# A change to a kernel

A Trainium2 kernel in raw Bass. Each change is traced through the code before it is run; then its result is given, and at the end why.

## The inputs

From the reference program:

~~~python
D_MODEL = 1024
BATCH = 1
SEQ = 256
DEPTH = 2
EPS = 1e-6
BLOCK_Q = 128
D_FF = 2816
GLA_HEADS = 4
GLA_DK = 64
GLA_DV = 128
GLA_GATE_RANK = 16
GLA_GATE_NORMALIZER = 16.0
GLA_CHUNK = 64
FOX_HEADS = 8
FOX_DH = 64
DSA_HEADS = 16
DSA_DH = 64
DSA_LATENT = 256
IDX_HEADS = 8
IDX_DIM = 64
TOPK_MAX = 256
T5_BUCKETS = 32
T5_MAX_DIST = 128
N_EVEN = (DEPTH + 1) // 2
N_ODD = DEPTH // 2
EVEN_SIZES = (GLA_HEADS * GLA_DK, GLA_HEADS * GLA_DK, GLA_HEADS * GLA_DV, GLA_HEADS * GLA_DV, GLA_GATE_RANK,
              FOX_HEADS * FOX_DH, FOX_HEADS * FOX_DH, FOX_HEADS * FOX_DH, FOX_HEADS)
ODD_SIZES = (DSA_HEADS * DSA_DH, DSA_LATENT, IDX_HEADS * IDX_DIM, IDX_DIM, IDX_HEADS)
D_IN_EVEN = sum(EVEN_SIZES)
D_IN_ODD = sum(ODD_SIZES)
EVEN_SPLITS = tuple(int(v) for v in np.cumsum(EVEN_SIZES)[:-1])
ODD_SPLITS = tuple(int(v) for v in np.cumsum(ODD_SIZES)[:-1])
D_MIX_EVEN = GLA_HEADS * GLA_DV + FOX_HEADS * FOX_DH
D_MIX_ODD = DSA_HEADS * DSA_DH
N_HEADS = 8
def setup_inputs(seed=0):
    out = dict(first_inputs(seed))
    for name, value in second_inputs(seed + 1).items():
        if name != "x":
            out[name + "_2"] = value
    return out
def setup_inputs(seed=0):
    import zlib
    import numpy as np
    out = dict(_drawn_inputs(seed))
    spreads = {}
    factors = {'gla_b_gate': 5.069,
     'gla_norm_g': 3.243,
     'mla_kv_norm_g': 8.0,
     'final_norm_g': 2.691,
     'conv_dw_b_2': 7.91,
     'conv_ln_g_2': 26.032,
     'conv_ln_b_2': 24.769}
    for name, (base, spread) in spreads.items():
        noise = np.random.default_rng([zlib.crc32(name.encode()), seed]).standard_normal(out[name].shape)
        drawn = base * np.exp(spread * noise) if base else spread * noise
        out[name] = __import__('jax').numpy.asarray(drawn.astype(out[name].dtype))
    for name, factor in factors.items():
        out[name] = (out[name] * factor).astype(out[name].dtype)
    return out
~~~

## The kernel

This version passes the check below. Parts that the changes do not touch are left out, as marked.

~~~python
import math
from contextlib import ExitStack
import numpy as np
import concourse.bass as bass
from concourse import mybir
ALU = mybir.AluOpType
ACT = mybir.ActivationFunctionType
F32 = mybir.dt.float32
F32R = mybir.dt.float32r
I32 = mybir.dt.int32
P = 128
T = 256
TB = T // P
D = 1024
KT = D // P
# ... lines 16 to 31 left out
CT = CW // P
# ... lines 33 to 36 left out
BIAS_COLS = 384
# ... lines 38 to 40 left out
DOWN = {"ffn": (8, 8, 6), "sq": (8, 8, 8, 8)}
FF_TILES = FF // P
FF2_TILES = FF2 // P
# ... lines 44 to 52 left out
def constants():
# ... lines 54 to 58 left out
    freq = np.zeros((P, 1), np.float32)
    turn = np.zeros((P, P), np.float32)
# ... lines 61 to 66 left out
def tiles(w):
# ... lines 68 to 76 left out
    for n, row, at in VECTORS:
# ... lines 78 to 96 left out
def weight_chunks(a):
    def columns(w, starts, width=256):
        return [tiles(w)[:, :, at:at + width] for at in starts]
# ... lines 100 to 110 left out
    ffn = [feed_forward("ffn", a["ffn_w_in"][i // 2, i % 2], a["ffn_w_out"][i // 2, i % 2]) for i in range(4)]
# ... lines 112 to 124 left out
class Signal:
    def __init__(self, sem):
        self.sem, self.first, self.times, self.total = sem, {}, {}, 0
    def plan(self, stage, times):
        self.first[stage], self.times[stage] = self.total, times
        self.total += times
    def at(self, stage, n=None):
        return self.first[stage] + (self.times[stage] if n is None else n)
def shifted(value, turn, per_turn):
    return value if turn is None else turn * per_turn + value
def build(nc, A, out, upto=None):
# ... lines 136 to 138 left out
    def signal(name):
        return Signal(ctx.enter_context(nc.semaphore(name)))
    STAGES = [("rms", "rms0"), ("ffn", "ffn0"), ("rms", "rms1"), ("even", "even"), ("rms", "rms2"), ("ffn", "ffn1"),
# ... lines 142 to 146 left out
    if upto is not None:
        STAGES = STAGES[:[s for _, s in STAGES].index(upto) + 1]
    KIND = {s: k for k, s in STAGES}
    CHUNKS_OF = {"ffn": 2 * FF_STEPS + 4 * len(DOWN["ffn"]), "sq": FF2_STEPS + 4 * len(DOWN["sq"]), "even": 16, "odd": 11, "mix": 26}
    base, n_chunks = {}, 0
    for kind, s in STAGES:
# ... lines 153 to 158 left out
    xn = sb("xn", [P, KT, T])
# ... lines 160 to 166 left out
    ones = sb("ones", [P, P])
# ... lines 168 to 186 left out
    class Carver:
        def __init__(self, at=0):
            self.at = at
        def take(self, size, pattern=None, **sizes):
            v = arena[:, self.at:self.at + size]
            self.at += size
            assert self.at <= ARENA, self.at
            return v.rearrange(pattern, **sizes) if pattern else v
    TWO = ("p (f t) -> p f t", {"f": 2})
# ... lines 196 to 198 left out
    cosT, sinT, ang, turns, red, posi = (even_const[:, n * T:(n + 1) * T] for n in range(6))
    part_turns, posi = posi, posi.bitcast(I32)
    turn, freq = even_const[:, 6 * T:6 * T + P], even_const[:, 6 * T + P:6 * T + P + 1]
# ... lines 202 to 224 left out
    osq, oroot, orstd = Carver(at_z).take(4 * T), Carver(at_e).take(4 * T), Carver(at_k).take(4 * T)
    c = Carver(ARENA - ATT)
    ns, pr, pt = (c.take(4 * 384, "p (b k) -> p b k", b=4) for _ in range(3))
    c = Carver(7 * 512)
# ... lines 229 to 234 left out
    m = Carver(at_w)
    bm, dm = m.take(4 * 384, "p (b k) -> p b k", b=4), m.take(384)
    assert m.at <= c.at
    wuv = c.take(2 * D, "p (l n) -> p l n", l=2)
# ... lines 239 to 244 stand in the diff
    sc = c.take(384)
    m8 = c.take(TB * 8, "p (b n) -> p b n", b=TB)
    c = Carver(ARENA - 7 * 384)
# ... lines 248 to 250 left out
    c = Carver()
# ... lines 252 to 259 left out
    assert c.at <= FF2_TILES * 2 * T
    psum = ctx.enter_context(nc.psum_tensor("bank", [P, 8, 512], F32))
    bank = [psum[:, i, :] for i in range(8)]
    STAT = 6
    RSTD, LATE = bank[STAT][:, T:2 * T], bank[7][:, 0:T]
    LATE_COLS, SQUARE_COLS = bank[STAT][:, 0:TB], bank[STAT][:, TB:2 * TB]
# ... lines 266 to 270 left out
    chunk_used = signal("chunk_used")
    x_loaded = [signal(f"x_loaded{q}") for q in range(4)]
    vec_loaded = signal("vec_loaded")
    const_made = signal("const_made")
    x_ready = signal("x_ready")
    sq_made = signal("sq_made")
# ... lines 277 to 282 stand in the diff
    dsq_made = signal("dsq_made")
    var_made = signal("var_made")
    inv_made = signal("inv_made")
# ... lines 286 to 288 left out
    xh_made = signal("xh_made")
    xl_made = signal("xl_made")
    right_out = signal("right_out")
# ... lines 292 to 297 stand in the diff
    hl_made = signal("hl_made")
    proj_out = signal("proj_out")
    wsm_loaded = signal("wsm_loaded")
# ... lines 301 to 320 left out
    rope_loaded = signal("rope_loaded")
# ... lines 322 to 343 left out
    x_of, xstage, heads_of = {}, "in", {}
    for kind, s in STAGES:
        x_of[s] = xstage
# ... lines 347 to 352 stand in the diff
                xl_made.plan(s, KT)
            else:
                x_ready.plan(s, KT)
                xstage = s
        if kind == "even":
            proj_out.plan(s, 12)
            xh_made.plan(s, 1 + 4)
            xl_made.plan(s, 1 + 4)
            x_ready.plan(s, 4)
            xstage = s
            heads_of[s] = 8
        if kind == "odd":
            proj_out.plan(s, 7)
            xh_made.plan(s, 8)
            xl_made.plan(s, 8)
            x_ready.plan(s, 4)
            xstage = s
            heads_of[s] = 16
        if kind == "mod":
            for g in (xn_made, xh_made, xl_made):
                g.plan(s, KT)
        if kind == "mix":
            heads_of[s] = 8
            proj_out.plan(s, 18)
            glu_made.plan(s, 1)
            conv_made.plan(s, CONV_K * 2)
            for g, n in ((rope_pe, 4), (rope_dve, 4), (ao_made, 4), (cln_pe, 2), (cln_act, 3 + CT), (cln_dve, 1 + CT),
                         (xh_made, 1 + 2 + 4), (xl_made, 1 + 2 + 4), (merged, 4), (y_out, 4), (x_ready, 4)):
# ... lines 381 to 387 stand in the diff
            xstage = s
        if kind == "sq":
            y_out.plan(s, KT)
        if s in heads_of:
            for g in (score_made, ns_made, p_made, pn_made, pt_made, pt_out, pv_made):
                g.plan(s, heads_of[s])
        if kind in ("ffn", "sq"):
            steps = FF_STEPS if kind == "ffn" else FF2_STEPS
            right_out.plan(s, steps * (2 if kind == "ffn" else 1))
            if kind == "ffn":
                b_made.plan(s, steps)
# ... lines 399 to 404 stand in the diff
    def xr(stage, k):
        src = x_of[stage]
        return x_ready.at(src, k + 1 if x_ready.times[src] == KT else k // 2 + 1)
# ... lines 408 to 413 left out
    G_PE = {n: i + 1 for i, n in enumerate(["z", "G", "kt", "A", "kv", "o", "ostat"])}
    G_ACT = {n: i + 1 for i, n in enumerate(["glow", "z", "lnz", "lnf", "gs", "decays", "keT", "osq", "oroot"])}
    G_DVE = {n: i + 1 for i, n in enumerate(["fz", "zabs", "fabs", "gk", "fsum", "decayed", "A", "state", "o"])}
    EVEN = ["small", 0, "z", 1, "gk", 2, "G", 3, "decay", 4, 5, "kt", 6, "A", 7, "kv", 8, "o", 9, "norm", 10, 11, "halves"]
# ... lines 418 to 449 left out
    NEXT = {s: n for (_, s), (_, n) in zip(STAGES, STAGES[1:])}
# ... lines 451 to 490 left out
    def _(sp):
        for q in range(4):
            sp.dma_start(x[:, 2 * q:2 * q + 2, :], A["x"][:, 2 * q:2 * q + 2, :]).then_inc(x_loaded[q].sem, 16)
            if q == 0:
                sp.dma_start(vecT[:, :, :], A["vectors"]).then_inc(vec_loaded.sem, 16)
        def sp_small():
            sp.wait_ge(const_made.sem, N_CONST)
            sp.dma_start(wsm[:, :, 0:40], A["even_small"]).then_inc(wsm_loaded.sem, 16)
            sp.dma_start(wgate[0:16, :], A["gla_w_gate"][0]).then_inc(wsm_loaded.sem, 16)
            sp.dma_start(bgate[0:1, :], A["gla_b_gate"]).then_inc(wsm_loaded.sem, 16)
            sp.dma_start(bfox[32:40, :], A["fox_b_f"].rearrange("a h -> h a")).then_inc(wsm_loaded.sem, 16)
        def load(c, source=None, turn=None, per_turn=0):
            if c >= RING:
                sp.wait_ge(lo_made.sem, shifted(c - RING + 1, turn, per_turn))
            if turn is None:
                sp.dma_start(raw[:, c % RING, wide(c)], A["chunks"][c, :, wide(c)]).then_inc(loaded[c % RING].sem, 16)
            else:
                sp.dma_start(raw[:, c % RING, :], A["chunks"][bass.ds(source, 1), :, :].rearrange("o p n -> (o p) n")).then_inc(loaded[c % RING].sem, 16)
        def sp_ffn(s):
            n_in, steps = ffn_chunks(s)
            c0 = base[s]
            def load_ada(n, slot, times):
                l, first = ADA_OF[s]
                if times is not None:
                    sp.wait_ge(ada_summed.sem, times)
                sp.dma_start(ada_raw[:, slot, :], A["ada"][bass.ds(n + (24 * l + first), 1), :, :].rearrange("o p n -> (o p) n")).then_inc(ada_loaded[slot].sem, 16)
            def step(i, st, turn):
# ... lines 518 to 520 left out
                if s == "ffn0" and st == 0:
                    sp.dma_start(csil[:, :], A["c_2"].broadcast_to((P, D))).then_inc(c_loaded.sem, 16)
                    sp_small()
                if s not in ADA_OF:
                    return
                if st == 1:
                    if s != "ffn0":
                        sp.wait_ge(x_ready.sem, x_ready.at(x_of[s]))
                    load_ada(0, 0, None)
                if turn is not None and st == 2:
                    load_ada(turn * 2 + 1, 1, shifted(ada_summed.at(s, 0), turn, 2))
                if turn is not None and st == 4:
                    load_ada(turn * 2 + 2, 0, shifted(ada_summed.at(s, 1), turn, 2))
                if st in (8, 9):
                    load_ada(st - 3, (st - 3) % 2, ada_summed.at(s, st - 4))
            steps_of(sp, s, step)
            for g, j, c, k, n in down_chunks(s):
                load(c)
                d = len(DOWN["ffn"]) * g + j
                if s in ADA_OF and d in ADA_FETCH:
                    n = ADA_FETCH[d]
                    load_ada(n, n % 2, ada_summed.at(s, n - 1))
            if s == "ffn1":
                for dst, src in ((posi, A["positions_2"].broadcast_to((P, T))),
                                 (freq, A["rope_freq"]), (turn, A["rope_turn"])):
                    sp.dma_start(dst, src).then_inc(rope_loaded.sem, 16)
        def sp_even(s):
            for n in range(16):
                load(base[s] + n)
        def sp_odd_small():
            sp.wait_ge(x_ready.sem, x_ready.at("even"))
            sp.dma_start(wsm[:, :, :], A["odd_small"]).then_inc(wsm_loaded.sem, 16)
        def sp_odd(s):
            for n in range(7):
                load(base[s] + n)
                if n == 2:
                    sp.wait_ge(x_ready.sem, x_ready.at("ffn2"))
                    sp.dma_start(wukT, A["w_uk"]).then_inc(wuk_loaded.sem, 16)
                if n == 3:
                    sp.dma_start(wuv, A["w_uv"]).then_inc(wuv_loaded.sem, 16)
                if n == 4:
                    sp.wait_ge(ada_summed.sem, ada_summed.at("ffn2"))
                    src = bass.AP(A["bias_rows"].tensor, 0, [[1, P], [BIAS_COLS, 16], [1, T]])
                    sp.dma_start(bias8, src).then_inc(bias_loaded.sem, 16)
# ... lines 565 to 569 left out
        for kind, s in STAGES:
# ... lines 571 to 580 left out
        for k in range(KT):
            sp.wait_ge(x_ready.sem, x_ready.at(xstage, k + 1))
            sp.dma_start(out[:, k, :], x[:, k, :]).then_inc(stored.sem, 16)
        sp.wait_ge(stored.sem, 16 * KT)
    @block.gpsimd
    def _(pool):
        made = [0]
        def const(ins):
            made[0] += 1
            ins.then_inc(const_made.sem, 1)
# ... lines 591 to 605 left out
        for at in (0, 256):
# ... lines 607 to 612 left out
        def pool_odd(s):
            pool.wait_ge(bias_scaled.sem, 1)
            pool.wait_ge(mla_dve.sem, M_DVE["mask"])
            for h in range(heads_of[s]):
# ... lines 617 to 619 left out
                pool.tensor_tensor(bm[:, h % 4, P:384], bias8[:, h, ::-1], dm[:, P:384], ALU.add).then_inc(bm_made.sem, 1)
        def link(ins):
            n_step[0] += 1
            ins.then_inc(pool_step.sem, 1)
            pool.wait_ge(pool_step.sem, n_step[0])
        n_step = [0]
        def pool_rope():
            pool.wait_ge(rope_loaded.sem, 16 * 3)
            link(pool.tensor_copy(turns, posi))
            link(pool.tensor_scalar(ang, turns, freq, None, ALU.mult))
            for i in range(2):
                link(pool.tensor_scalar(turns, ang, 1 / (2 * math.pi), 0.25 * i, ALU.mult, ALU.add))
                link(pool.tensor_scalar(turns, turns, ROUND, ROUND, ALU.add, ALU.subtract))
                if i == 1:
                    pool.wait_ge(rope_made.sem, 2)
                src = ang
                for part in TWO_PI:
                    link(pool.tensor_scalar(part_turns, turns, part, None, ALU.mult))
                    link(pool.tensor_tensor(red, src, part_turns, ALU.subtract))
                    src = red
                link(pool.tensor_scalar(red, red, 0.5 * math.pi * i, PI_BELOW, ALU.add, ALU.min))
                pool.tensor_scalar(red, red, -PI_BELOW, None, ALU.max).then_inc(rope_made.sem, 1)
        def pool_mix(s):
            l, acc, first = int(s[3:]), cacc[:, 2:4, :], n_step[0]
            pool.wait_ge(glu_made.sem, glu_made.at(s))
            for ct in (2, 3):
                pool.tensor_scalar(cacc[:, ct, :], hpad[:, ct, 0:T], vec(2 + l, ct), vec(1, V_DWB + 4 * l + ct), ALU.mult,
                                   ALU.add).then_inc(pool_step.sem, 1)
            with pool.Fori(0, (CONV_K - 1) // 2) as g:
                for b in range(2):
                    w = vecT[:, 2 + l, bass.ds(g * (2 * CT) + ((1 + b) * CT + 2), 2)].unsqueeze(2).broadcast_to((P, 2, T))
                    pool.tensor_tensor(ptmp[:, b, :, :], hpad[:, 2:4, bass.ds(g * 2 + (1 + b), T)], w, ALU.mult).then_inc(pool_step.sem, 1)
                    pool.wait_ge(pool_step.sem, g * 4 + (first + 3 + 2 * b))
# ... lines 653 to 659 stand in the diff
                pool_mix(s)
            if s == "ffn1":
                pool_rope()
    @block.tensor
    def _(pe):
# ... lines 665 to 668 left out
        def tile_of(c, k, m, n):
            at = slice(k * n + m * P, k * n + (m + 1) * P)
            return wh[:, c % RING, at], wl[:, c % RING, at]
# ... lines 672 to 690 stand in the diff
            per = n_in * STEP_BODY
            def pair(o, k, hi_w, lo_w, halves, start, stop):
                pe.matmul(o[:, 0:T], lo_w, halves[:, 0, :], start=start, stop=False, skip_group_check=True)
                return pe.matmul(o.rearrange("p (h t) -> p h t", h=2), hi_w, halves, start=False, stop=stop, skip_group_check=True)
            def up(c, st, turn, first):
                pe.wait_ge(lo_made.sem, shifted(c + 1, turn, per))
                tiles = [(k, f) for k in range(KT) for f in range(2)] if c == c0 else [(k, f) for f in range(2) for k in range(KT)]
                for k, f in tiles:
# ... lines 699 to 701 left out
                last.then_inc(chunk_used.sem, 1)
# ... lines 703 to 716 left out
            for g, j, c, k0, n in down_chunks(s):
# ... lines 718 to 720 left out
                if g >= 2 and j == 0:
                    pe.wait_ge(x_ready.sem, x_ready.at(s, 2 * (g - 1)))
                for m in range(2):
# ... lines 724 to 734 stand in the diff
                pe.wait_ge(xl_made.sem, xl_made.at(moving, k + 1))
                for m in range(2):
                    last = three(bank[2][:, m * T:(m + 1) * T], *tile_of(c, k, m, T), xh[:, k, :], xl[:, k, :],
                                 start=(k == 0 and m == 0), stop=(k == KT - 1), skip_group_check=True)
            last.then_inc(chunk_used.sem, 1)
        def pe_chunk(s, n, c, tokens_out):
# ... lines 741 to 753 left out
            last.then_inc(chunk_used.sem, 1)
        def ready(s, k):
            return {"mix": 3 + 1 + k // 2, "even": 1 + max(0, k - 3), "odd": k + 1}[KIND[s]]
        def pe_out(s, c0):
            pe.wait_ge(lo_made.sem, c0 + 2)
            if KIND[s] == "mix":
                pe.wait_ge(merged.sem, merged.at(s, 2))
            for ks in (range(0, 4), range(4, KT)):
                for j in range(2):
                    for m in range(2):
                        for k in ks:
                            pe.wait_ge(xl_made.sem, xl_made.at(s, ready(s, k)))
                            last = three(bank[2 + j][:, m * T:(m + 1) * T], *tile_of(c0 + j, k, m, T), xh[:, k, :], xl[:, k, :],
                                         start=(k == 0 and m == 0), stop=(k == KT - 1), skip_group_check=True)
                    if ks[0] > 0:
                        last.then_inc(chunk_used.sem, 1)
            for j in range(2, 4):
                c = c0 + j
                pe.wait_ge(lo_made.sem, c + 1)
                if j >= 2:
                    if KIND[s] == "mix":
                        pe.wait_ge(y_out.sem, y_out.at(s, j - 1))
                    else:
# ... lines 777 to 783 stand in the diff
                last.then_inc(chunk_used.sem, 1)
        def pe_attention(s, meanwhile=None):
            H = heads_of[s]
# ... lines 787 to 868 left out
        def pe_even(s, moving):
# ... lines 870 to 904 left out
            def chunk_states():
                pe.wait_ge(gla_dve.sem, G_DVE["A"])
# ... lines 907 to 1002 left out
        def pe_mix(s, moving):
# ... lines 1004 to 1026 left out
            for ct in range(CT):
                last = pe.matmul(bank[6][:, 0:T], ones[:, :], cacc[:, ct, :], start=(ct == 0), stop=(ct == CT - 1))
            last.then_inc(cln_pe.sem, 1)
            pe.wait_ge(proj_out.sem, proj_out.at(s))
            for n in range(4):
                c, first = c0 + 18 + n, (0, 4, 2, 6)[n]
                if n == 1:
                    pe.wait_ge(cln_act.sem, cln_act.at(s, 2))
                    for ct in range(CT):
                        last = pe.matmul(bank[7][:, 0:T], ones[:, :], ctmp[:, ct, :], start=(ct == 0), stop=(ct == CT - 1))
# ... lines 1037 to 1045 left out
                last.then_inc(chunk_used.sem, 1)
            pe_out(s, c0 + 22)
        def pe_ln(s):
            def columns(at, src, k, start, stop):
                for b in range(TB):
# ... lines 1051 to 1068 stand in the diff
                last = pe.matmul(RSTD[:, b * P:(b + 1) * P], col[:, 2, b:b + 1].broadcast_to((P, P)), ident[:, :], start=True, stop=True)
            last.then_inc(spread.sem, 1)
        pe_setup()
        moving = None
        for (_, before), (kind, s) in zip([(None, None)] + STAGES, STAGES):
            if kind == "rms":
                pe_rms(s)
                moving = s
            if kind in ("ffn", "sq"):
# ... lines 1078 to 1086 left out
            if kind == "ln":
                pe_ln(s)
    @block.scalar
    def _(act):
        def hi(c, turn=None, per_turn=0):
# ... lines 1092 to 1094 left out
            if c >= RING:
                act.wait_ge(chunk_used.sem, shifted(c - RING + 1, turn, per_turn))
            at = wide(c) if turn is None else slice(0, CHUNK)
            act.activation(wh[:, c % RING, at], raw[:, c % RING, at], ACT.Copy).then_inc(hi_made.sem, 1)
        def act_squares(s, tiles):
            for k in tiles:
                if s == "rms0":
                    act.wait_ge(x_loaded[k // 2].sem, 16)
                else:
                    act.wait_ge(x_ready.sem, xr(s, k))
                act.activation(xn[:, k, :], x[:, k, :], ACT.Square).then_inc(sq_made.sem, 1)
        def fetch(func):
            act.activation(early[:, :], epsc[:, 0:1], func)
        def act_rms(s):
# ... lines 1109 to 1113 left out
            act.wait_ge(stat_made.sem, stat_made.at(s))
            act.activation(root[:, :], bank[STAT][:, 0:T], ACT.Sqrt, scale=1.0 / D, bias=epsc[:, 0:1]).then_inc(root_made.sem, 1)
# ... lines 1116 to 1119 left out
            for k in range(KT):
                act.wait_ge(xn_made.sem, xn_made.at(s, k + 1))
                act.activation(xh[:, k, :], xn[:, k, :], ACT.Copy).then_inc(xh_made.sem, 1)
# ... lines 1123 to 1125 left out
        def act_ffn(s):
# ... lines 1127 to 1129 left out
            def step(i, st, turn):
                c = c0 + n_in * st
                mine = slice(2 * i, 2 * i + 2) if turn is None else bass.ds(i * 2, 2)
                if n_in == 1:
                    act.wait_ge(chunk_used.sem, shifted(c + 1, turn, per))
# ... lines 1135 to 1139 left out
                    if st == 1:
                        act_ln_bias(x_of[s])
                    return
                act.wait_ge(chunk_used.sem, shifted(c + 1, turn, per))
# ... lines 1144 to 1147 left out
                act.wait_ge(chunk_used.sem, shifted(c + 2, turn, per))
# ... lines 1149 to 1153 left out
                    act.wait_ge(c_loaded.sem, 16)
                    act.activation(csil[:, :], csil[:, :], ACT.Silu).then_inc(ada_summed.sem, 1)
            steps_of(act, s, step)
# ... lines 1157 to 1164 stand in the diff
                        act.activation(qy[:, k % 4, :], bank[2 * (g % 2) + m][:, 0:T], ACT.Identity,
                                       scale=ada(int(s[2:]), 5, k, 1)).then_inc(y_out.sem, 1)
                if g >= 1 and j == 0 and KIND[NEXT[s]] == "rms":
                    act_squares(NEXT[s], range(2 * g - 2, 2 * g))
                if c < last:
                    hi(c + RING)
                if KIND[s] == "sq" and (g, j) == (3, 1):
                    act_early_mean(NEXT[s])
                if KIND[s] == "sq" and (g, j) == (3, 2):
                    for q in range(3):
                        act_square(NEXT[s], q)
                if s == "ffn2" and (g, j) == (0, 1):
                    act_rope()
        n_step = [0]
        def link(ins):
            n_step[0] += 1
            ins.then_inc(act_step.sem, 1)
            act.wait_ge(act_step.sem, n_step[0])
        def act_chunk(s, n, c, func=ACT.Copy, pj=pj):
            act.wait_ge(chunk_used.sem, c + 1)
# ... lines 1185 to 1239 left out
        def act_even(s):
            c0 = base[s]
            act.wait_ge(ada_summed.sem, ada_summed.at("ffn0"))
            def small():
                act.wait_ge(small_made.sem, 1)
                act.activation(glow[0:16, :], bank[STAT][0:16, 0:T], ACT.Copy).then_inc(gla_act.sem, 1)
# ... lines 1246 to 1279 left out
            def halves():
                act.wait_ge(chunk_used.sem, c0 + 12)
# ... lines 1282 to 1293 left out
        def act_odd(s):
            c0 = base[s]
            act.wait_ge(ada_summed.sem, ada_summed.at("ffn2"))
# ... lines 1297 to 1333 left out
        def act_rope():
            for dst, at in ((sinT, 1), (cosT, 3)):
                act.wait_ge(rope_made.sem, at)
                act.activation(dst, red, ACT.Sin).then_inc(rope_made.sem, 1)
        def act_mod(s, before):
            i = MODS.index(s)
            act.wait_ge(fold_made.sem, i // 2 + 1)
            for k in range(KT):
                act.wait_ge(xn_made.sem, xn_made.at(s, k + 1))
                act.activation(xh[:, k, :], xn[:, k, :], ACT.Identity, bias=fold[:, i, 1, k:k + 1]).then_inc(xh_made.sem, 1)
# ... lines 1344 to 1346 left out
        def act_ln_bias(s):
# ... lines 1348 to 1350 left out
            for k in range(KT):
                act.wait_ge(ln_made.sem, ln_made.at(s, k + 1))
                act.activation(x[:, k, :], x[:, k, :], ACT.Identity, bias=vec(0, b + KT * l + k)).then_inc(x_ready.sem, 1)
        def act_mix(s):
# ... lines 1355 to 1379 left out
            for i in range(4):
# ... lines 1381 to 1383 left out
                act.activation(xh[:, 2 * i:2 * i + 2, :], xn[:, 2 * i:2 * i + 2, :], ACT.Copy).then_inc(xh_made.sem, 1)
# ... lines 1385 to 1387 left out
        def act_scaled(s, c0, l, part):
            for j in range(4):
                act.wait_ge(chunk_used.sem, c0 + j + 1)
                if j >= 2:
                    act.wait_ge(x_ready.sem, x_ready.at(s, j - 1))
# ... lines 1393 to 1403 left out
        def act_early_mean(s):
            act.wait_ge(early_sum.sem, early_sum.at(s))
            act.activation(rstd[:, :], bank[STAT][:, 0:T], ACT.Copy, scale=1.0 / (6 * P)).then_inc(early_mean.sem, 1)
            fetch(ACT.Sqrt)
        def act_square(s, q):
            act.wait_ge(cen_made.sem, cen_made.at(s, q + 1)) if q < 3 else act.wait_ge(x_ready.sem, xr(s, 7))
            act.activation(xn[:, 2 * q:2 * q + 2, :], x[:, 2 * q:2 * q + 2, :], ACT.Square).then_inc(sq_made.sem, 1)
        def act_ln(s):
            act_square(s, 3)
            act.wait_ge(stat_made.sem, stat_made.at(s))
            act.activation(dsq[:, :], LATE_COLS, ACT.Square, scale=1.0 / D).then_inc(dsq_made.sem, 1)
            act.wait_ge(var_made.sem, var_made.at(s))
            act.activation(col[:, 1, :], col[:, 0, :], ACT.Sqrt, bias=epsc[:, 1:2]).then_inc(root_made.sem, 1)
            if s == STAGES[-1][1]:
                act_ln_bias(s)
        for kind, s in STAGES:
# ... lines 1420 to 1434 left out
    def _(dve):
        def lo(c, turn=None, per_turn=0):
# ... lines 1437 to 1443 left out
        def xrest(s, k):
            dve.wait_ge(xh_made.sem, xh_made.at(s, k + 1))
            dve.tensor_tensor(xl[:, k, :], xn[:, k, :], xh[:, k, :].bitcast(F32), ALU.subtract).then_inc(xl_made.sem, 1)
        def dve_rms(s):
            dve.wait_ge(root_made.sem, root_made.at(s))
# ... lines 1449 to 1452 left out
            for k in range(KT):
                scaled(xn, V_NORM + int(s[3:]) * KT, k).then_inc(xn_made.sem, 1)
# ... lines 1455 to 1460 left out
        def dve_early(s):
            dve.wait_ge(early_mean.sem, early_mean.at(s))
            both = rstd[:, :].unsqueeze(1).broadcast_to((P, 2, T))
            late = x[:, 6:8, :]
            dve.scalar_tensor_tensor(out=late, in0=both, scalar=-1.0 / ALPHA, in1=late, op0=ALU.mult, op1=ALU.add).then_inc(late_moved.sem, 1)
# ... lines 1466 to 1468 left out
        def scaled(dst, gain, k, rstd=rstd[:, :]):
            return dve.scalar_tensor_tensor(out=dst[:, k, :], in0=x[:, k, :], scalar=vec(0, gain + k), in1=rstd,
                                            op0=ALU.mult, op1=ALU.mult)
        def ada_dots(s, n, turn=None):
# ... lines 1473 to 1481 left out
            dve.tensor_tensor(adaT[:, l, 0, cols], dots[:, n % 2, :], vecT[:, 1, biases], ALU.add).then_inc(ada_biased.sem, 1)
        def dve_ffn(s):
# ... lines 1484 to 1486 left out
            def step(i, st, turn):
                c = c0 + n_in * st
                mine = slice(2 * i, 2 * i + 2) if turn is None else bass.ds(i * 2, 2)
                if n_in == 1:
                    first = 2 + 2 * (st % 3)
                    dve.wait_ge(right_out.sem, shifted(right_out.at(s, st + 1), turn, STEP_BODY))
                    dve.tensor_tensor(qa, psum[:, first:first + 2, 0:T], qa, ALU.add).then_inc(a_made.sem, 1)
# ... lines 1494 to 1503 left out
                dve.tensor_tensor(ra, psum[:, 4:6, 0:T], ra, ALU.add).then_inc(a_made.sem, 1)
                lo(c + RING, turn, per)
                dve.wait_ge(right_out.sem, shifted(right_out.at(s, 2 * st + 2), turn, 2 * STEP_BODY))
                dve.tensor_tensor(rb, psum[:, 6:8, 0:T], rb, ALU.add).then_inc(b_made.sem, 1)
# ... lines 1508 to 1522 left out
            last = base[s] + CHUNKS_OF[KIND[s]] - 1
            if KIND[s] == "sq":
# ... lines 1525 to 1532 stand in the diff
                                                     op0=ALU.mult, op1=ALU.add).then_inc(left_added.sem, 1)
                        else:
                            dve.wait_ge(y_out.sem, y_out.at(s, k + 1))
                            if k == 6:
# ... lines 1537 to 1544 stand in the diff
                                                 op0=ALU.mult, op1=ALU.add).then_inc(x_ready.sem, 1)
                if c < last:
                    lo(c + RING)
                if KIND[s] == "sq" and (g, j) == (3, 1):
                    dve_early(NEXT[s])
                d = len(DOWN["ffn"]) * g + j
                if KIND[s] == "ffn" and d in ADA_AFTER:
                    ada_dots(s, ADA_AFTER[d])
                if KIND[s] == "ffn" and d == 10:
                    dve_ada(s)
                    if s == "ffn1":
# ... lines 1556 to 1559 left out
        def link(ins):
            n_step[0] += 1
            ins.then_inc(dve_step.sem, 1)
# ... lines 1563 to 1629 left out
        def dve_out(s, c0):
            for j in range(4):
                dve.wait_ge(chunk_used.sem, c0 + j + 1)
                xs = x[:, 2 * j:2 * j + 2, :].rearrange("p k t -> p (k t)")
                dve.tensor_tensor(xs, bank[2 + j % 2][:, :], xs, ALU.add).then_inc(x_ready.sem, 1)
                if j < 3:
                    lo(c0 + j + RING)
        def dve_even(s):
            c0 = base[s]
            dve.wait_ge(ada_summed.sem, ada_summed.at("ffn0"))
            def small():
                dve.wait_ge(small_made.sem, 1)
                dve.tensor_scalar(fz[32:40, :], bank[STAT][32:40, 0:T], bfox[32:40, 0:1], None, ALU.add).then_inc(gla_dve.sem, 1)
# ... lines 1643 to 1648 left out
            def log_sigmoid():
# ... lines 1650 to 1653 left out
                dve.tensor_tensor_scan(fsum[32:40, :], onesT[32:40, :], fz[32:40, :], 0.0, ALU.mult, ALU.add).then_inc(gla_dve.sem, 1)
# ... lines 1655 to 1663 left out
            def scores():
                dve.wait_ge(gla_pe.sem, G_PE["A"])
# ... lines 1666 to 1704 left out
        def dve_odd(s):
            c0 = base[s]
            dve.wait_ge(ada_summed.sem, ada_summed.at("ffn2"))
# ... lines 1708 to 1738 left out
            def mask():
                dve.wait_ge(mla_pe.sem, M_PE["K3"])
                link(dve.tensor_scalar(dm, sc, 0.5 * (PICKED + NEG), NEG, ALU.is_gt, ALU.mult))
                dve.tensor_tensor(dm, dm, cmask[:, :], ALU.add).then_inc(mla_dve.sem, 1)
# ... lines 1743 to 1750 left out
        def dve_ada(s):
# ... lines 1752 to 1754 left out
            dve.tensor_scalar(adaT[:, l, 1, at], adaT[:, l, 0, at], 1.0, None, ALU.add).then_inc(ada_made.sem, 1)
# ... lines 1756 to 1768 left out
        def dve_mod(s, before):
            i = MODS.index(s)
            dve.wait_ge(fold_made.sem, i // 2 + 1)
            src = RSTD if KIND[before] == "ln" else rstd[:, :]
# ... lines 1773 to 1777 left out
            def rest(k):
                dve.wait_ge(xh_made.sem, xh_made.at(s, k + 1))
                dve.scalar_tensor_tensor(out=xl[:, k, :], in0=xn[:, k, :], scalar=fold[:, i, 1, k:k + 1], in1=xh[:, k, :].bitcast(F32),
                                         op0=ALU.add, op1=ALU.subtract).then_inc(xl_made.sem, 1)
# ... lines 1782 to 1788 left out
        def dve_ln_gain(s):
            if s == "final":
                for k in range(KT):
                    scaled(x, V_FINAL, k).then_inc(x_ready.sem, 1)
# ... lines 1793 to 1802 left out
        def dve_mix(s):
# ... lines 1804 to 1807 left out
            def convolve(count):
                for j, ct in taps[:count]:
                    n = j * 2 + ct
                    w, src = vec(2 + l, j * CT + ct), hpad[:, ct, j:j + T]
                    acc = bank[1][:, ct * T:(ct + 1) * T]
                    if j == 0:
                        dve.wait_ge(glu_made.sem, glu_made.at(s))
                        dve.tensor_scalar(acc, src, w, vec(1, V_DWB + 4 * l + ct), ALU.mult, ALU.add).then_inc(conv_made.sem, 1)
                    else:
                        dve.wait_ge(conv_made.sem, conv_made.at(s, n - 1))
                        dve.scalar_tensor_tensor(out=cacc[:, ct, :] if j == CONV_K - 1 else acc, in0=src, scalar=w, in1=acc,
                                                 op0=ALU.mult, op1=ALU.add).then_inc(conv_made.sem, 1)
                del taps[:count]
            def gated():
                dve.wait_ge(proj_out.sem, proj_out.at(s, 4))
                link(dve.memset(hpad[:, :, 0:CONV_K - 1], 0.0))
                tiles = lambda n: pm[:, n:n + 2, :].rearrange("p n (j t) -> p (n j) t", j=2)
                dve.tensor_tensor(hpad[:, :, CONV_K - 1:], tiles(0), tiles(2), ALU.mult).then_inc(glu_made.sem, 1)
            def rope(first):
                for i in range(2):
# ... lines 1828 to 1834 left out
                    dve.tensor_tensor(split(pm[:, n, :]), split(pm[:, n, :]), t, ALU.add).then_inc(rope_dve.sem, 1)
# ... lines 1836 to 1854 left out
            dve.tensor_tensor(cacc, cacc, cmu.unsqueeze(1).broadcast_to((P, CT, T)), ALU.subtract).then_inc(cln_dve.sem, 1)
            def gate_attention(n):
                dve.wait_ge(chunk_used.sem, c0 + 18 + n + 1)
# ... lines 1858 to 1861 left out
            def merge(n):
                dve.wait_ge(chunk_used.sem, c0 + 20 + n + 1)
                for q in range(2):
# ... lines 1865 to 1867 left out
                    dve.tensor_tensor(m, m, t, ALU.add).then_inc(merged.sem, 1)
                for i in (2 * n, 2 * n + 1):
                    dve.wait_ge(xh_made.sem, xh_made.at(s, 3 + i + 1))
                    at = slice(2 * i, 2 * i + 2)
                    dve.tensor_tensor(xl[:, at, :], xn[:, at, :], xh[:, at, :].bitcast(F32), ALU.subtract).then_inc(xl_made.sem, 1)
# ... lines 1873 to 1889 left out
            dve.wait_ge(x_ready.sem, x_ready.at(x_of[s]))
            for j in range(4):
                dve.wait_ge(y_out.sem, y_out.at(s, j + 1))
                xs = flat(x[:, 2 * j:2 * j + 2, :])
                dve.scalar_tensor_tensor(out=xs, in0=xs, scalar=ALPHA, in1=yt[:, j % 2, :], op0=ALU.mult, op1=ALU.add).then_inc(x_ready.sem, 1)
                if j < 3:
                    lo(c0 + 22 + j + RING)
                if j == 2:
                    dve_early(NEXT[s])
                    dve.wait_ge(late_moved.sem, late_moved.at(NEXT[s]))
        def dve_ln(s):
            dve.wait_ge(late_sum.sem, late_sum.at(s))
# ... lines 1902 to 1916 left out
        for (_, before), (kind, s) in zip([(None, None)] + STAGES, STAGES):
# ... lines 1918 to 1948 left out
~~~

## The check

Each version is built for the chip and then run in the instruction-level simulator with its race detector on. The run must end, and the outputs must be finite and agree with the reference within bounds. A version can fail by a data race, a semaphore race, a deadlock, NaN or inf, wrong values, a read of memory that it has not written, or a refusal by the build. The simulator fills memory that was never written with NaN and refuses most reads of bytes that still belong to an earlier tile.

## Change 1, to the kernel above

~~~diff
--- before.py
+++ after.py
@@ -239,6 +239,8 @@
     bias8 = c.take(16 * T, "p (h k) -> p h k", h=16)
     csq = Carver(at_w - 8 * T).take(2 * T)
     assert c.at <= ARENA - ATT
+    c = Carver(FF2_TILES * 2 * T + 8 * T)
+    six, sixq = c.take(512, TWO[0], f=2), c.take(512, TWO[0], f=2)
     Vm = xn[:, :, :].rearrange("p (b a) t -> p b (a t)", b=TB)
     c = Carver(ARENA - ATT)
     rl = c.take(2 * 384, "p (b k) -> p b k", b=2)
@@ -277,6 +279,9 @@
     stat_made = signal("stat_made")
     root_made = signal("root_made")
     early_sum = signal("early_sum")
+    fold_step = signal("fold_step")
+    four_folded = signal("four_folded")
+    six_folded = signal("six_folded")
     early_mean = signal("early_mean")
     late_sum = signal("late_sum")
     late_moved = signal("late_moved")
@@ -292,6 +297,7 @@
     a_made = signal("a_made")
     b_made = signal("b_made")
     left_added = signal("left_added")
+    tile_done = signal("tile_done")
     act_made = signal("act_made")
     h_made = signal("h_made")
     hh_made = signal("hh_made")
@@ -347,6 +353,8 @@
         if kind == "rms":
             for g, n in ((sq_made, KT), (stat_made, 1), (root_made, 1), (rstd_made, 1)):
                 g.plan(s, n)
+            if s != "rms0":
+                six_folded.plan(s, 1)
             if s != "final":
                 xn_made.plan(s, KT)
                 xh_made.plan(s, KT)
@@ -381,7 +389,7 @@
                 g.plan(s, n)
             xstage = s
         if kind == "ln":
-            for g, n in ((early_sum, 1), (early_mean, 1), (late_sum, 1), (late_moved, 1), (stat_made, 1), (dsq_made, 1), (var_made, 1), (root_made, 1),
+            for g, n in ((four_folded, 1), (six_folded, 1), (early_sum, 1), (early_mean, 1), (late_sum, 1), (late_moved, 1), (stat_made, 1), (dsq_made, 1), (var_made, 1), (root_made, 1),
                          (inv_made, 1), (spread, 1), (cen_made, 4), (sq_made, 4), (rstd_made, int(s != STAGES[-1][1])), (ln_made, KT),
                          (x_ready, KT)):
                 g.plan(s, n)
@@ -399,6 +407,7 @@
                 act_made.plan(s, steps)
             for g in (a_made, h_made, hh_made, hl_made):
                 g.plan(s, steps)
+            tile_done.plan(s, 4)
             left_added.plan(s, KT)
             x_ready.plan(s, KT)
             xstage = s
@@ -653,7 +662,27 @@
                     pool.tensor_tensor(acc, acc, ptmp[:, b, :, :], ALU.add).then_inc(pool_step.sem, 1)
             n_step[0] += per_conv
             assert n_step[0] == pool_conv[s]
+        n_fold = [0]
+        def fold_link(ins):
+            n_fold[0] += 1
+            ins.then_inc(fold_step.sem, 1)
+            pool.wait_ge(fold_step.sem, n_fold[0])
+        def pool_six(s, to, ready):
+            pool.wait_ge(sq_made.sem, sq_made.at(s, ready[0]))
+            fold_link(pool.tensor_tensor(to, xn[:, 0:2, :], xn[:, 2:4, :], ALU.add))
+            pool.wait_ge(sq_made.sem, sq_made.at(s, ready[1]))
+            fold_link(pool.tensor_tensor(to, to, xn[:, 4:6, :], ALU.add))
+            pool.tensor_tensor(to[:, 0, :], to[:, 0, :], to[:, 1, :], ALU.add).then_inc(six_folded.sem, 1)
+        def pool_ln(s):
+            pool.wait_ge(x_ready.sem, xr(s, 3))
+            fold_link(pool.tensor_tensor(six, x[:, 0:2, :], x[:, 2:4, :], ALU.add))
+            pool.tensor_tensor(six[:, 0, :], six[:, 0, :], six[:, 1, :], ALU.add).then_inc(four_folded.sem, 1)
+            pool_six(s, sixq, (2, 3))
         for kind, s in STAGES:
+            if kind == "rms" and s != "rms0":
+                pool_six(s, six, (4, 6))
+            if kind == "ln":
+                pool_ln(s)
             if kind == "odd":
                 pool_odd(s)
             if kind == "mix":
@@ -672,19 +701,20 @@
         def pe_setup():
             pe.wait_ge(const_made.sem, N_CONST)
         def pe_rms(s):
-            pe_stats(s, range(6 if KIND.get(x_of[s]) == "ffn" else 0, KT))
-        def pe_stats(s, tiles):
-            for k in tiles:
+            if s != "rms0":
+                pe.wait_ge(six_folded.sem, six_folded.at(s))
+                pe.matmul(bank[STAT][:, 0:T], ones[:, :], six[:, 0, :], start=True, stop=False)
+            for k in range(0 if s == "rms0" else 6, KT):
                 pe.wait_ge(sq_made.sem, sq_made.at(s, k + 1))
                 last = pe.matmul(bank[STAT][:, 0:T], ones[:, :], xn[:, k, :], start=(k == 0), stop=(k == KT - 1))
-            if tiles[-1] == KT - 1:
-                last.then_inc(stat_made.sem, 1)
-        def pe_early(s, tiles):
-            for k in tiles:
+            last.then_inc(stat_made.sem, 1)
+        def pe_early(s):
+            pe.wait_ge(four_folded.sem, four_folded.at(s))
+            pe.matmul(bank[STAT][:, 0:T], ones[:, :], six[:, 0, :], start=True, stop=False)
+            for k in (4, 5):
                 pe.wait_ge(x_ready.sem, xr(s, k))
-                last = pe.matmul(bank[STAT][:, 0:T], ones[:, :], x[:, k, :], start=(k == 0), stop=(k == 5))
-            if tiles[-1] == 5:
-                last.then_inc(early_sum.sem, 1)
+                last = pe.matmul(bank[STAT][:, 0:T], ones[:, :], x[:, k, :], start=False, stop=(k == 5))
+            last.then_inc(early_sum.sem, 1)
         def pe_ffn(s, moving):
             n_in, steps = ffn_chunks(s)
             c0 = base[s]
@@ -724,11 +754,11 @@
                     for k in range(n):
                         last = pair(bank[2 * (g % 2) + m], k0 + k, *tile_of(c, k, m, T), hx[:, k0 + k, :, :],
                                     start=(k0 + k == 0), stop=(j == len(DOWN[KIND[s]]) - 1 and k == n - 1))
+                    if m == 0 and j == len(DOWN[KIND[s]]) - 1:
+                        last.then_inc(tile_done.sem, 1)
                 last.then_inc(chunk_used.sem, 1)
-                if g >= 1 and j == 1 and KIND[s] == "ffn":
-                    pe_stats(NEXT[s], range(2 * g - 2, 2 * g))
-                if g >= 1 and j == 1 and KIND[s] == "sq":
-                    pe_early(NEXT[s], range(2 * g - 2, 2 * g))
+                if (g, j) == (3, 1) and KIND[s] == "sq":
+                    pe_early(NEXT[s])
         def pe_first_chunk(s, c, moving):
             pe.wait_ge(lo_made.sem, c + 1)
             for k in range(KT):
@@ -777,7 +807,7 @@
                         pe.wait_ge(x_ready.sem, x_ready.at(s, j - 1))
                 for m in range(2):
                     if KIND[s] == "mix" and j == 3 and m == 1:
-                        pe_early(NEXT[s], range(0, 6))
+                        pe_early(NEXT[s])
                     for k in range(KT):
                         last = three(bank[2 + j % 2][:, m * T:(m + 1) * T], *tile_of(c, k, m, T), xh[:, k, :], xl[:, k, :],
                                      start=(k == 0), stop=(k == KT - 1))
@@ -1051,18 +1081,23 @@
                     last = pe.matmul(at[:, b:b + 1], src[:, k, b * P:(b + 1) * P], ones[:, 0:1], start=(start and b == 0), stop=stop,
                                      skip_group_check=True)
                 return last
-            for k in range(4):
-                pe.wait_ge(sq_made.sem, sq_made.at(s, k // 2 + 1))
-                columns(SQUARE_COLS, xn, k, k == 0, False)
+            def first_six(start):
+                pe.wait_ge(six_folded.sem, six_folded.at(s))
+                return columns(SQUARE_COLS, sixq, 0, start, False)
+            folded_first = s[3] == "b"
+            if folded_first:
+                first_six(True)
             for k in (6, 7):
                 pe.wait_ge(x_ready.sem, xr(s, k))
                 last = pe.matmul(LATE, ones[:, :], x[:, k, :], start=(k == 6), stop=(k == 7))
             last.then_inc(late_sum.sem, 1)
             for k in (6, 7):
-                columns(LATE_COLS, x, k, False, k == 7)
-            for k in range(4, KT):
-                pe.wait_ge(sq_made.sem, sq_made.at(s, k // 2 + 1))
-                last = columns(SQUARE_COLS, xn, k, False, k == KT - 1)
+                columns(LATE_COLS, x, k, k == 6 and not folded_first, k == 7)
+            if not folded_first:
+                first_six(False)
+            pe.wait_ge(sq_made.sem, sq_made.at(s, 4))
+            for k in (6, 7):
+                last = columns(SQUARE_COLS, xn, k, False, k == 7)
             last.then_inc(stat_made.sem, 1)
             pe.wait_ge(inv_made.sem, inv_made.at(s))
             for b in range(TB):
@@ -1157,8 +1192,8 @@
             last = base[s] + CHUNKS_OF[KIND[s]] - 1
             for g, j, c, _, _ in down_chunks(s):
                 if KIND[s] == "sq" and j == len(DOWN["sq"]) - 1:
-                    act.wait_ge(chunk_used.sem, c + 1)
                     for m in range(2):
+                        act.wait_ge(*((tile_done.sem, tile_done.at(s, g + 1)) if m == 0 else (chunk_used.sem, c + 1)))
                         k = 2 * g + m
                         if k >= 4:
                             act.wait_ge(left_added.sem, left_added.at(s, k - 3))
@@ -1525,8 +1560,8 @@
                 dve.wait_ge(x_ready.sem, x_ready.at(x_of[s]))
             for g, j, c, _, _ in down_chunks(s):
                 if j == len(DOWN[KIND[s]]) - 1:
-                    dve.wait_ge(chunk_used.sem, c + 1)
                     for m in range(2):
+                        dve.wait_ge(*((tile_done.sem, tile_done.at(s, g + 1)) if m == 0 else (chunk_used.sem, c + 1)))
                         k = 2 * g + m
                         if KIND[s] == "ffn":
                             dve.scalar_tensor_tensor(out=x[:, k, :], in0=bank[2 * (g % 2) + m][:, 0:T], scalar=0.5, in1=x[:, k, :],
@@ -1537,8 +1572,6 @@
                                 dve.wait_ge(late_moved.sem, late_moved.at(NEXT[s]))
                             dve.scalar_tensor_tensor(out=x[:, k, :], in0=x[:, k, :], scalar=ALPHA, in1=qy[:, k % 4, :],
                                                      op0=ALU.mult, op1=ALU.add).then_inc(left_added.sem, 1)
-                    for m in range(2):
-                        k = 2 * g + m
                         scale = 0.5 if KIND[s] == "ffn" else ada(int(s[2:]), 5, k, 1)
                         dve.wait_ge(left_added.sem, left_added.at(s, k + 1))
                         dve.scalar_tensor_tensor(out=x[:, k, :], in0=bank[2 * (g % 2) + m][:, T:2 * T], scalar=scale, in1=x[:, k, :],
~~~

### Trace

1. The hunks, in order:
 - Arena: `six` and `sixq`, 512 columns each, from `FF2_TILES * 2 * T + 8 * T`.
 - Semaphores: `fold_step`, `four_folded`, `six_folded`, `tile_done`.
 - Plans: `six_folded` once per rms except rms0; `four_folded` and `six_folded` once per ln; `tile_done` 4 per ffn/sq.
 - Pool: `pool_six` and `pool_ln`, called at the head of the stage loop.
 - PE: `pe_rms` and `pe_early` take the folded tile; `pe_stats` goes.
 - PE down: `tile_done` raised after m=0 of the last j; the `pe_early` call moves to (3,1), or stays at j=3, m=1 for mix.
 - `pe_ln`: square columns from `sixq`, with start flags depending on `s[3] == "b"`.
 - ACT and DVE down: wait `tile_done` for m=0 and `chunk_used` for m=1; the two DVE m loops merge.

2. Placement of `six`. With `DOWN["sq"]` = 8+8+8+8 = 32 tiles, FF2_TILES is 32, so `six` covers 16384+2048 = 18432 to 18943 and `sixq` 18944 to 19455. The mix buffers carved from `Carver()` are asserted to end by 16384. ARENA and the owners of the 2048 columns in front are left out, as are several other carvings, so nothing is concluded on space or overlap from these lines.

3. Operands of the folds. `six` is viewed as `p f t`, f=2, shape [128,2,256]; `xn[:, 0:2, :]` has the same shape. All are SBUF fp32 on GpSimd, which is legal. In `pool_six` the first add is waited on through `fold_step`, and so is the second, before the in-place half sum. Counts run 1, 2, ... with a wait after each increment.

4. Square counts. For rms, `act_squares` increments once per tile: 4 covers tiles 0 to 3 and 6 covers 4 and 5. For ln, `act_square` handles two tiles per increment: 2 covers 0 to 3 and 3 covers 4 and 5. The pairs `(4, 6)` and `(2, 3)` match the writers.

5. Are the squares overwritten while Pool reads them? At rms, `xn` is rewritten by `scaled(xn, ...)` after `root_made`, which follows `stat_made`, which follows PE's wait on `six_folded`. The last fold raises `six_folded` after both links have been waited on. That chain orders the rewrite.

6. Early release of m=0. For g=0, m=0 PE writes bank 0, raises `tile_done` to 1, then writes bank 1. DVE reads bank 0 only until `chunk_used` says bank 1 is done. The Trainium skill's PSUM page puts the collision at bank × quadrant, and these are different banks. In sq, ACT reads bank 0 for k=0, raises `y_out`, then reads bank 1; DVE waits for `y_out` k+1 before taking bank 0's upper half, so they stay apart. At g=2 PE waits `x_ready.at(s, 2)`, meaning k=0 and k=1 are both finished; at g=3 it waits for 4. Order of `left_added` and `x_ready` remains ascending. The `qy` slot wait `left_added.at(s, k-3)` asks for 1 at k=4, which DVE has already passed.

7. PE accumulation. In `pe_rms` for rms1, the matmul on `six[:, 0, :]` has `start=True`, then k=6 has start False and k=7 stops: six tiles plus two. For rms0, the range 0 to 7 keeps `start=(k == 0)`. In `pe_early` the fold of four is the start, then k=4 and 5. `six` half 0 is thus read after `four_folded`, and nothing else writes it before the next rms. Sums are correct.

8. `pe_ln` flags. In the "b" form `first_six(True)` starts the bank, and `LATE_COLS` then has start False on columns whose bits were cleared, so it overwrites on first write. In the other form k=6, b=0 starts, then `SQUARE_COLS` begins without start on clear bits. Both match the per-column behaviour of `has_written`.

9. Where does Pool sit when each fold is due? Pool's queue now carries work that the tensor engine needs in every rms, so its older waits matter. The loop ends with `if s == "ffn1": pool_rope()`. The fold for the rms after ffn1 is issued in the next iteration, hence behind the whole of `pool_rope`. Does `pool_rope` depend on anything later?

10. Run `pool_rope`. It waits `rope_loaded` 48, loaded by SP at the end of ffn1. With i=0 it produces `red` and raises `rope_made` to 1. With i=1, after rounding `turns`, it executes `pool.wait_ge(rope_made.sem, 2)`. The second increment comes from `act_rope`: wait for 1, `Sin` into `sinT`, `.then_inc(rope_made.sem, 1)`.

11. When is `act_rope` issued? The printed call is `if s == "ffn2" and (g, j) == (0, 1): act_rope()`, in ACT's down loop of ffn2. Pool therefore cannot pass the wait until ACT is inside the down projection of ffn2.

12. What precedes ffn2? STAGES begins rms0, ffn0, rms1, even, rms2, ffn1. Its continuation is left out, but `sp_odd` waits on `x_ready.at("ffn2")`, so ffn2 stands before odd, and each printed ffn is fed by an rms that sets `moving`. The stage between ffn1 and ffn2 is then rms3. For it `pe_rms` executes `pe.wait_ge(six_folded.sem, six_folded.at(s))`. Only Pool raises `six_folded`, and earlier stages supply just their own counts (rms1 one, rms2 two), so count 3 is missing.

13. Close the cycle. Pool waits for `rope_made` 2 before folding rms3. PE waits for that fold before raising `stat_made` for rms3. ACT in `act_rms` waits `stat_made.at(s)` before moving to ffn2. ACT issues the `Sin` only in ffn2. No engine can break this. In the former code PE summed the squares itself, so Pool could stay parked through rms3 harmlessly. Could ACT reach the call another way? Its dispatch lines are left out, but stages go in order and the printed call is tied to ffn2.

14. Remaining Pool neighbours. `pool_odd` waits for `mla_dve` mask and odd precedes its following rms, so no cycle shows there. `pool_mix` likewise ends before its ln stage. Only `pool_rope` waits for work of a later stage.

15. Weighing: the bank hand-over and fold arithmetic hold on the printed lines; the arena overlap cannot be decided. The cycle Pool → ACT (ffn2) → PE rms3 → Pool is schedule-independent. The forecast is that the version hangs once rms3 is reached.

Verdict before the run: it deadlocks (chance of passing: 4 in 100).

### Result

The version deadlocked.

~~~text
DeadlockException: Deadlock detected!
simulate(): machine quiescent with 49 timeline(s) still parked — deadlock:
  core 0 I-1136: parked on SemWait { wait: SyncWait { sync_type: semaphore, id: 163, ant_name: Some("rope_made"), wait_mode: sem_ge_imm, wait_value: Some(2), wait_reg: None }, receive_overhead_ns: 35 }
  core 0 I-12590: parked on SemWait { wait: SyncWait { sync_type: semaphore, id: 114, ant_name: Some("stat_made"), wait_mode: sem_ge_imm, wait_value: Some(4), wait_reg: None }, receive_overhead_ns: 8 }
[cut]
~~~

## Trying a fix

Steps 9 to 13 found it: the park on `rope_made` 2 is Pool's in `pool_rope`; that on `stat_made` 4 is rms3's. The message is cut. One cure is that Pool folds rms3 before that wait; issuing `pool_rope` in ffn2, beside `act_rope`, supplies this and keeps the folds.

~~~diff
--- before.py
+++ after.py
@@ -688,5 +688,5 @@
             if kind == "mix":
                 pool_mix(s)
-            if s == "ffn1":
+            if s == "ffn2":
                 pool_rope()
     @block.tensor
~~~

Pool now folds rms3 first, so PE can raise `stat_made` 4 and ACT can enter ffn2, where `act_rope` answers `rope_made` 1 and 3. The rope operands come from SP at the end of ffn1, and no count changes. The remaining risk is placement: `six` may share arena columns with `wukT`, `wuv` or `bias8`, whose loads do not wait for the fold's reader. The left-out carvings leave that open. Chance of passing: 72 in 100.

The patched version passed the check.

The run confirms that the simulator completes with the fold ahead of `pool_rope`; it was not run on a chip. The patch cures the fault and gives up starting `pool_rope` before rms3's fold. In Pool's queue that puts `pool_rope` right after `pool_six` for rms3. The forecast's "do not wait for the fold's reader" is false of `wukT`, `wuv` and `bias8` for rms3's fold: `sp_odd` executes `sp.wait_ge(x_ready.sem, x_ready.at("ffn2"))` ahead of all three, and that count comes after PE has read the fold. For the next fold, rms4's, it is a guess: `load` puts `sp.wait_ge(lo_made.sem, ...)` ahead of those loads, and what that orders depends on the left-out `RING`.

## Why change 1 failed

The rule comes from the code: an in-order queue must not hold work that another engine needs behind a wait that can be satisfied only once that work is done, whether directly or through other engines. Before the change PE summed the squares itself, so a parked Pool blocked nothing. The Trainium skill's page on debugging hangs names unsatisfiable waits as a cause, so a chip would hang too (not run).

The trace in hindsight. The forecast was right. Steps 9 to 13 decided it. Step 9 is false in "needs in every rms": the code has `if kind == "rms" and s != "rms0"`, so rms0 has no fold.

Step 2 called the asserted buffers "the mix buffers", though the lines naming them are left out. Step 12 inferred the stage between ffn1 and ffn2 from other lines; the result supports it.

Step 7's claim that nothing else writes `six` before the next rms rested on unprinted placements and stage order, and is too strong: `pool_ln` writes `six` at every ln, and where a second ln comes before the next rms it writes it again. The arena doubt of step 2 is settled only for the simulator, since the patched version keeps those placements and passes.

To carry over. When work that another engine needs is added to an in-order queue, list the waits already ahead of it in that queue and check that none of them can be satisfied only after the new work is done, following the dependences through the other engines.
